# A change to a kernel

A Trainium2 kernel in Tile. Each change is traced through the code before it is run; then its result is given, and at the end why.

## The inputs

From the reference program:

~~~python
D_MODEL = 2048
BATCH = 1
SEQ = 256
DEPTH = 1
EPS = 1e-6
D_MIX = 2 * D_MODEL
CONV_WIDTH = 4
LRU_WIDTH = D_MIX // 2
LRU_HEADS = 16
LRU_HEAD_DIM = LRU_WIDTH // LRU_HEADS
LRU_C = 8.0
SSD_WIDTH = D_MIX - LRU_WIDTH
SSD_HEAD_DIM = 64
SSD_HEADS = SSD_WIDTH // SSD_HEAD_DIM
SSD_GROUPS = 4
HEADS_PER_GROUP = SSD_HEADS // SSD_GROUPS
SSD_STATE = 128
SSD_CHUNK = 128
SSD_GN = SSD_GROUPS * SSD_STATE
XBC_WIDTH = SSD_WIDTH + 2 * SSD_GN
O_LRU_GATE = 0
O_LRU_X = O_LRU_GATE + LRU_WIDTH
O_SSD_Z = O_LRU_X + LRU_WIDTH
O_SSD_XBC = O_SSD_Z + SSD_WIDTH
O_SSD_DT = O_SSD_XBC + XBC_WIDTH
IN_WIDTH = O_SSD_DT + SSD_HEADS
PEER_HEADS = 8
PEER_KEYS = 128
PEER_EXPERTS = PEER_KEYS * PEER_KEYS
PEER_TOPK = 16
PEER_QDIM = 256
PEER_HALF = PEER_QDIM // 2
PEER_BLOCK = 128
kernel_name = "hybrid_rglru_ssd_peer_adaln"
~~~

The reference program's inputs, by name, type and shape:

~~~text
x: float32 [1, 256, 2048]
c: float32 [1, 2048]
w_ada: float32 [1, 2048, 12288]
b_ada: float32 [1, 12288]
norm1_g: float32 [1, 2048]
w_in: float32 [1, 2048, 9248]
lru_conv_w: float32 [1, 4, 2048]
lru_conv_b: float32 [1, 2048]
lru_w_a: float32 [1, 16, 128, 128]
lru_b_a: float32 [1, 16, 128]
lru_w_i: float32 [1, 16, 128, 128]
lru_b_i: float32 [1, 16, 128]
lru_lambda: float32 [1, 2048]
ssd_conv_w: float32 [1, 4, 3072]
ssd_conv_b: float32 [1, 3072]
ssd_dt_bias: float32 [1, 32]
ssd_a_log: float32 [1, 32]
ssd_d: float32 [1, 32]
ssd_norm_g: float32 [1, 2048]
w_out: float32 [1, 4096, 2048]
norm2_g: float32 [1, 2048]
peer_w_q: float32 [1, 2048, 2048]
peer_sub_keys: float32 [1, 8, 2, 128, 128]
peer_u: float32 [1, 16384, 2048]
peer_v: float32 [1, 16384, 2048]
final_norm_g: float32 [2048]
~~~

## The kernel

This version passes the check below. Parts that the changes do not touch are left out, as marked.

~~~python
import math
from contextlib import ExitStack
import concourse.bass as bass
import concourse.tile as tile
from concourse import mybir
from concourse._compat import with_exitstack
FT = mybir.dt.float32
FR = mybir.dt.float32r
F16 = mybir.dt.float16
F8 = mybir.dt.float8e4
U32 = mybir.dt.uint32
I32 = mybir.dt.int32
AF = mybir.ActivationFunctionType
OP = mybir.AluOpType
AX = mybir.AxisListType
T = 256
D = 2048
KD = D // 128
EPS = 1e-6
NE = 73
JD = 48
J1 = 128 - JD
E1 = J1 * 128
GSCALE = 4096.0
# ... lines 25 to 43 stand in the diff
for _n, _w in (("c", 16), ("b_ada", 96), ("g1", 16), ("g2", 16), ("lcw", 64), ("lcb", 16),
               ("lba", 16), ("lbi", 16), ("lam", 16), ("scw", 96), ("scb", 24), ("dtb", 1),
               ("alog", 1), ("dsk", 16), ("sng", 16)):
    COLS[_n] = (_off, _w)
    _off += _w
NCOL = _off
@with_exitstack
def hybrid_kernel(ctx, tc, xT, cols, w_ada, w_in, lru_w, w_o1, w_o2, w_q, keys, u_t, v_t, fng, out):
    nc = tc.nc
    pe, act, dve, pool, sp = nc.tensor, nc.scalar, nc.vector, nc.gpsimd, nc.sync
    ctx.enter_context(tc.manual_schedule())
    const = ctx.enter_context(tc.tile_pool(name="const", bufs=1))
    psum = ctx.enter_context(tc.tile_pool(name="psum", bufs=1, space=bass.MemoryType.PSUM))
    wp = ctx.enter_context(tc.tile_pool(name="wp", bufs=1))
    keep = ctx.enter_context(tc.tile_pool(name="keep", bufs=1))
    mixs = ExitStack()
    mix = mixs.enter_context(tc.tile_pool(name="mix", bufs=1))
    def bank(n):
        return psum.tile([128, 512], FT, name=f"b{n}")
    pair = keep.tile([128, 8, 256], FT, name="X01")
    def xbuf(i):
        return pair[:, 4 * i:4 * i + 4] if i < 2 else keep.tile([128, 4, 256], FT, name=f"X{i}")
    def bc(ap, *shape):
        return ap.to_broadcast(list(shape))
    cc = const.tile([128, NCOL], FT, name="cc")
    sp.dma_start(cc, cols)
    def col(name, i=0, n=1):
        o, w = COLS[name]
        return cc[:, o + i:o + i + n]
    ident = const.tile([128, 128], FT, name="ident")
    mask = mix.tile([128, 128], FT, name="mask")
    ones = const.tile([128, 128], FT, name="ones")
    epsc = const.tile([128, 1], FT, name="epsc")
    dve.memset(ones, 1.0)
    dve.memset(epsc, EPS)
    pool.affine_select(ident, ones, pattern=[[-1, 128]], compare_op=OP.is_equal, fill=0.0,
                       base=0, channel_multiplier=1)
# ... lines 81 to 89 stand in the diff
    korder = KORDER
    items.extend(w_o1[n] for n in range(32))
    items.extend(w_o2[d][:, q * 1024:(q + 1) * 1024] for d in range(8) for q in range(4))
    for q in range(4):
        for n in range(0, NQ, 2):
            items.append(w_q[n:n + 2, :, q * 512:(q + 1) * 512].rearrange("e p c -> p e c"))
    for e in range(NQ, 16):
        for h in range(2):
            items.append(w_q[e][:, h * 1024:(h + 1) * 1024])
    for n in range(J1 // 4):
        for kp in range(8):
            items.append(u_t[4 * n:4 * n + 4, :, kp * 256:(kp + 1) * 256].rearrange("j p c -> p j c"))
    n_alt = len(items)
    items.extend(u_t[J1 + jj][:, h * 1024:(h + 1) * 1024] for jj in range(JD) for h in range(2))
    items.extend(v_t[J1 + jj][:, h * 1024:(h + 1) * 1024] for h in range(2) for jj in range(JD))
    st = {"dma": 0, "split": 0, "use": 0, "lag": 2}
    raws, hls, los = {}, {}, []
    def issue_dma():
        n = st["dma"]
        if n < len(items):
            raws[n] = wp.tile([128, 1024], FT, name="raw", bufs=NRAW)
            o = raws[n]
            if len(items[n].shape) == 3:
                o = o.rearrange("p (e c) -> p e c", e=items[n].shape[1])
            (act if n >= n_alt and n % 2 else sp).dma_start(o, items[n])
            st["dma"] += 1
    def issue_split():
        n = st["split"]
        if n < len(items):
            r = raws.pop(n)
            t = wp.tile([128, 2, 1024], FR, name="hl", bufs=NHL)
            act.activation(t[:, 0], r, AF.Copy)
            hls[n] = t
            st["split"] += 1
            los.append((t, r))
        issue_lo(st["lag"] if n < len(items) else 0)
# ... lines 126 to 134 left out
    bg, bg2, stages, credit = [], [], [[] for _ in range(12)], [0.0]
    def defer(f, d=0):
        stages[d].append(f)
    def mid():
        fs = stages.pop(0)
        stages.append([])
        for f in fs:
            f()
    def bg_pop():
        for q in (bg, bg2):
            if q:
                pf, ef = q.pop(0)[:2]
                if pf:
                    pf()
                if ef:
                    defer(ef)
    def bg_pay(c):
        credit[0] = min(credit[0] + c, 6.0)
        n = 0
        while bg and bg[0][2] <= credit[0]:
            if bg[0][0] and n and not (n == 1 and len(bg[0]) > 3):
                break
            n += 1
            credit[0] -= bg[0][2]
            bg_pop()
    def bg_flush():
        while bg or bg2 or any(stages):
            bg_pop()
            mid()
    def softplus(o, x, t):
        ops = [lambda: dve.scalar_tensor_tensor(t[0], x, -1.0, x, op0=OP.mult, op1=OP.max),
               lambda: act.activation(t[0], t[0], AF.Exp, scale=-1.0),
               lambda: dve.tensor_scalar(t[1], t[0], 2.0, None, op0=OP.add),
# ... lines 168 to 170 left out
               lambda: dve.tensor_scalar(t[2], t[1], 2.0 / 15, 2.0 / 13, op0=OP.mult, op1=OP.add)]
        for d in (11, 9, 7, 5, 3, 1):
            ops.append(lambda: dve.tensor_mul(t[2], t[2], t[1]))
            ops.append(lambda d=d: dve.tensor_scalar(t[2], t[2], 2.0 / d, None, op0=OP.add))
        ops.append(lambda: dve.tensor_mul(t[2], t[2], t[0]))
        ops.append(lambda: dve.scalar_tensor_tensor(o, x, 0.0, t[2], op0=OP.max, op1=OP.add))
        return ops
    cact = const.tile([128, 16], FT, name="cact")
    act.activation(cact, col("c", 0, 16), AF.Silu)
    lsp = mix.tile([128, 16], FT, name="lsp")
    lspn = mix.tile([128, 16], FT, name="lspn")
    tq = mix.tile([128, 5, 16], FT, name="tq")
    nega = mix.tile([128, 1], FT, name="nega")
    act.activation(nega, col("alog"), AF.Exp)
    dve.tensor_scalar(nega, nega, -1.0, None, op0=OP.mult)
    mod = const.tile([128, 6, 16], FT, name="mod")
    ar, aw = {}, {}
    n_a = 64
    cz = mix.tile([128, 16, 32], FT, name="cz", tag="acsr")
    pool.memset(cz, 0.0)
    dve.tensor_copy(cz[:, :, 0], cact)
    arow = keep.tile([128, 2, 512], FT, name="X2")
    def ada_load(n):
        if n < n_a:
            q, r = divmod(n, 16)
            sec, c8 = divmod(r, 8)
            tag = ("L0", "L1", "L2", "L3", "L4", "L5", "L6", "L7", "aa", "aa", "aa")[n % 11]
            ar[n] = mix.tile([128, 2, 512], FT, name="adw", tag=tag, bufs=3 if tag == "aa" else 1)
            o = (1 - sec) * D + q * 512
            sp.dma_start(ar[n], w_ada[c8 * 256:(c8 + 1) * 256, o:o + 512].rearrange("(k p) d -> p k d", p=128))
# ... lines 201 to 221 stand in the diff
        defer(cols_pe)
    def ada_fin(q, sec, p):
        q4 = slice(4 * q, 4 * q + 4)
        ks = range(4 * q, 4 * q + 4)
        dve.tensor_add(mod[:, sec, q4], p[:, :4], col("b_ada", 16 * sec + 4 * q, 4))
        if sec == 0:
            dve.scalar_tensor_tensor(mod[:, 0, q4], mod[:, 0, q4], 1.0, col("g1", 4 * q, 4),
                                     op0=OP.add, op1=OP.mult)
            for k in ks:
                act.activation(xx[:, 0, k, :], xx[:, 1, k, :], AF.Copy, scale=mod[:, 0, k:k + 1])
            return
        for k in ks:
            act.activation(hT[:, k, 0, :], xx[:, 0, k, :], AF.Identity, bias=mod[:, 1, k:k + 1])
        for k in ks:
            dve.scalar_tensor_tensor(hT[:, k, 1, :], xx[:, 0, k, :], mod[:, 1, k:k + 1],
                                     hT[:, k, 0, :].bitcast(FT), op0=OP.add, op1=OP.subtract)
    xx = mix.tile([128, 2, 16, 256], FT, name="xx", tag="Y1")
    for h in range(2):
        sp.dma_start(xx[:, 0, h * 8:(h + 1) * 8, :], xT[:, h * 8:(h + 1) * 8, :])
    for n in range(11):
        ada_load(n)
    for q in range(4):
        act.activation(xx[:, 1, 4 * q:4 * q + 4, :], xx[:, 0, 4 * q:4 * q + 4, :], AF.Square)
    p_ss = bank(5)
    for k in range(16):
        pe.matmul(p_ss[:, :256], ones, xx[:, 1, k, :], start=(k == 0), stop=(k == 15))
    rstd1 = mix.tile([128, 256], FT, name="rstd1", tag="rs")
    act.activation(rstd1, p_ss[:, :256], AF.Sqrt, scale=1.0 / D, bias=epsc)
    dve.reciprocal(rstd1, rstd1)
    for h in range(2):
        dve.tensor_mul(xx[:, 1, 8 * h:8 * h + 8, :], xx[:, 0, 8 * h:8 * h + 8, :],
# ... lines 253 to 279 stand in the diff
            for _ in range(NRAW):
                issue_dma()
        mid()
    issue_split()
    while any(stages):
# ... lines 285 to 297 stand in the diff
    ada = {"dma": 0, "use": 0, "acc": None, "bank": 6}
    adr = {}
    def ada_dma():
        n = ada["dma"]
        if n < len(adq):
            s, h, k = adq[n]
            adr[n] = mix.tile([128, 1024], FT, name="adr", bufs=2)
            o = {2: 2, 3: 4, 4: 3, 5: 5}[s] * D + h * 1024
            sp.dma_start(adr[n], w_ada[k * 128:(k + 1) * 128, o:o + 1024])
            ada["dma"] += 1
    pedue = []
    def pe_due(slot):
        while pedue and pedue[0][0] <= slot:
            pedue.pop(0)[1]()
    def ada_step(slot):
        u = ada["use"]
        if u >= len(adq):
            return
        s, h, k = adq[u]
        w = adr.pop(u)
        if k == 0:
            ada["acc"] = mix.tile([128, 1024], FT, name="adacc", bufs=2)
            dve.tensor_scalar(ada["acc"], w, cact[:, 0:1], None, op0=OP.mult)
        else:
            a = ada["acc"]
            dve.scalar_tensor_tensor(a, w, cact[:, k:k + 1], a, op0=OP.mult, op1=OP.add)
        ada["use"] += 1
        ada_dma()
        if k == 15:
            a = ada["acc"]
            def fin():
                p = bank(ada["bank"])
                for i in range(8):
                    pe.matmul(p[:, i:i + 1], a[:, i * 128:(i + 1) * 128], ones[:, 0:1], start=True, stop=True)
                def add():
                    m = mod[:, s, 8 * h:8 * h + 8]
                    dve.tensor_add(m, p[:, :8], col("b_ada", 16 * s + 8 * h, 8))
                    if s == 3:
                        dve.scalar_tensor_tensor(m, m, 1.0, col("g2", 8 * h, 8), op0=OP.add, op1=OP.mult)
                defer(add)
            pedue.append((slot + 2, fin))
    adt = [0.0]
    def ada_tick(rate, slot):
        adt[0] += rate
        while adt[0] >= 1.0:
            adt[0] -= 1.0
            ada_step(slot)
    y_ssd = None
    y_lru = {}
    L = [f"L{i}" for i in range(8)]
    def conv(o, ps, w, bcol, after=None):
        act.activation(o, ps, AF.Identity, scale=w[3], bias=bcol)
        def taps():
            for d in (1, 2, 3):
                dve.scalar_tensor_tensor(o[:, d:], ps[:, :T - d], w[3 - d], o[:, d:], op0=OP.mult, op1=OP.add)
            if after:
                defer(after)
        defer(taps)
    def silu2(o, u, x, scale, on_pool):
# ... lines 357 to 359 left out
        def pool_fin():
            pool.tensor_tensor(t, t, x, op=OP.mult)
            pool.tensor_tensor(o, t, x, op=OP.add)
        defer(pool_fin if on_pool else lambda: dve.scalar_tensor_tensor(o, t, 1.0, x, op0=OP.add, op1=OP.mult))
    def split_to(hi, lo, src):
        act.activation(hi, src, AF.Copy)
        dve.tensor_sub(lo, src, hi.bitcast(FT))
    def wide(ps, w, kk, x, k):
        c = slice(kk * 128, (kk + 1) * 128)
        pe.matmul(ps, w[:, 0, c], x[:, k].rearrange("p a b -> p (a b)"), start=(k == 0), stop=False,
                  skip_group_check=True)
        pe.matmul(ps[:, :256], w[:, 1, c], x[:, k, 0], start=False, stop=(k == 15), skip_group_check=True)
    def halves(o, ps):
        act.activation(o, ps[:, 256:], AF.Copy)
        dve.tensor_tensor(o, ps[:, :256], o, op=OP.add)
    S = {}
    identr = mix.tile([128, 128], FR, name="identr")
    act.activation(identr, ident, AF.Copy)
    hcw = mix.tile([128, 96], FT, name="hcw")
    hcb = mix.tile([128, 24], FT, name="hcb")
    hsng = mix.tile([128, 16], FT, name="hsng")
    for o, n, w in ((hcw, "scw", 96), (hcb, "scb", 24), (hsng, "sng", 16)):
        dve.tensor_scalar(o, col(n, 0, w), 0.5, None, op0=OP.mult)
    def dt_evac(ps):
        t1 = mix.tile([128, 4, 256], FT, name="dtt1", tag=L[0])
        t2 = mix.tile([128, 4, 256], FT, name="dtt2", tag=L[1])
        x, o, acs = t1[:, 3], t2[:, 0], t1[:, 2]
        dve.tensor_scalar(x, ps, col("dtb"), None, op0=OP.add)
        ops = softplus(o, x, [t1[:, i] for i in range(3)])
        def part(a, b):
            def go():
                for f in ops[a:b]:
                    f()
            return go
        def scan():
            dve.tensor_scalar(t1[:, 0], o, nega, None, op0=OP.mult)
            dve.memset(t1[:, 1], 1.0)
            for c in range(2):
                s = slice(c * 128, (c + 1) * 128)
                dve.tensor_tensor_scan(acs[:, s], t1[:, 1, s], t1[:, 0, s], 0.0, op0=OP.mult, op1=OP.add)
            S["ar"] = ar = mix.tile([128, 2, 256], FR, name="acsr")
            act.activation(ar[:, 0], acs, AF.Copy)
            defer(lambda: dve.tensor_sub(ar[:, 1], acs, ar[:, 0].bitcast(FT)))
        def scan2():
            act.activation(t2[:, 2, :128], acs[:, :128], AF.Exp, scale=-1.0, bias=acs[:, 127:128])
            defer(lambda: dve.tensor_mul(t2[:, 2, :128], t2[:, 2, :128], o[:, :128]))
        def cols_pe():
            S["pc"] = bank(6)[:, :160].rearrange("p (a b) -> p a b", a=5)
            for i, src in enumerate((acs[:32, :128], acs[:32, 128:], o[:32, :128], o[:32, 128:],
                                     t2[:32, 2, :128])):
                pe.transpose(S["pc"][:, i, :], src, ident[:32, :32])
        def cols_ew():
            S["cols"] = mix.tile([128, 5, 32], FT, name="scols")
            act.activation(S["cols"], S["pc"], AF.Copy)
        for n, f in ((0, part(0, 1)), (1, part(1, 2)), (2, part(2, 6)), (4, part(6, 9)), (5, part(9, 12)),
                     (6, part(12, 15)), (7, part(15, 18)), (8, part(18, 21)), (9, scan), (10, scan2)):
            defer(f, n)
        bg.extend([(None, None, 0), (cols_pe, cols_ew, 0)])
    def lam_ops():
        t = [tq[:, i] for i in range(3)]
        ops = softplus(tq[:, 4], tq[:, 3], t)
        def part(k, a, b):
            def go():
                if k == 0:
                    dve.tensor_scalar(tq[:, 3], col("lam", 0, 16), -1.0, None, op0=OP.mult)
                for f in ops[a:b]:
                    f()
                if k == 3:
                    dve.tensor_scalar(lsp, tq[:, 4], 8.0, None, op0=OP.mult)
                    dve.tensor_scalar(lspn, tq[:, 4], -8.0, None, op0=OP.mult)
            return go
        return [(None, part(0, 0, 1), 0), (None, part(1, 1, 2), 0), (None, part(2, 2, 11), 0),
                (None, part(3, 11, 21), 0)]
    def ssd_steps(g):
# ... lines 434 to 436 left out
        def a_pe():
            for c in range(2):
                Z["a", c] = b = bank(6 + c)
                for i in range(4):
                    pe.transpose(b[:, i * 128:(i + 1) * 128], xs[:, i, c * 128:(c + 1) * 128], ident)
        def a_ew():
            cl = S["cols"]
            Z["xdt"] = mix.tile([128, 2, 512], FT, name="xdt", tag=L[2])
            Z["xs"] = mix.tile([128, 2, 512], FT, name="xdest", tag=L[4])
# ... lines 446 to 449 left out
        def b_pe():
            b = bank(5)
# ... lines 452 to 456 left out
        def b_ew():
            Z["t"] = t = mix.tile([128, 3, 128], FT, name="cbt", tag=L[5])
            act.activation(t[:, 2], Z["b6"], AF.Copy)
            dve.tensor_tensor(t[:, 0:2], Z["b7"].rearrange("p (c l) -> p c l", c=2),
                              bc(mask[:, None, :], 128, 2, 128), op=OP.mult)
        def st_pe():
            Z["st"] = bank(6)
            pe.matmul(Z["st"], Z["t"][:, 2], Z["xs"][:, 0], start=True, stop=True)
        def st_ew():
            act.activation(Z["xs"][:, 1], Z["st"], AF.Copy)
        def r_pe(m):
            R[m] = bank(3 + m % 2)
# ... lines 469 to 473 left out
        def r_ew(m):
            cl = S["cols"]
            rv = R[m].rearrange("p (h c l) -> p h c l", h=2, c=2)
            if m % 2 == 0:
                Z["D"] = mix.tile([128, 2, 512], FT, name="Dm", tag="aa", bufs=3)
# ... lines 479 to 490 left out
        def y_pe(m):
            Y[m] = b = bank(5 + 2 * (m % 2))
# ... lines 493 to 498 left out
        def y_ew(m):
            if m == 0:
                Z["y"] = mix.tile([128, 4, 256], FT, name="yv", tag=L[0])
                Z["sq"] = mix.tile([128, 4, 256], FT, name="sqv", tag=L[1])
            y = Z["y"][:, m]
            dve.scalar_tensor_tensor(y, xs[:, m], col("dsk", 4 * g + m), Y[m][:, :256], op0=OP.mult, op1=OP.add)
            pool.tensor_tensor(y, y, zs[:, m], op=OP.mult)
            def sq():
                act.activation(Z["sq"][:, m], y, AF.Square)
                if m:
                    defer(lambda: pool.tensor_tensor(Z["sq"][:, 0], Z["sq"][:, 0], Z["sq"][:, m], op=OP.add))
            defer(sq)
        def h_pe():
            Z["h"] = bank(6)
            pe.matmul(Z["h"][:, :256], ones, Z["sq"][:, 0], start=True, stop=True)
        def h_ew():
            Z["rs"] = rs = mix.tile([128, 256], FT, name="rstd", tag="rs")
            act.activation(rs, Z["h"][:, :256], AF.Sqrt, scale=1.0 / 2048, bias=epsc)
# ... lines 517 to 522 stand in the diff
                for m in range(2):
                    act.activation(o[m][:, :, 0], sq[:, 2 * m:2 * m + 2], AF.Copy)
            def lo():
                for m in range(2):
                    dve.tensor_sub(o[m][:, :, 1], sq[:, 2 * m:2 * m + 2], o[m][:, :, 0].bitcast(FT))
            for m in range(4):
                dve.scalar_tensor_tensor(sq[:, m], Z["y"][:, m], hsng[:, 4 * g + m:4 * g + m + 1], Z["rs"],
                                         op0=OP.mult, op1=OP.mult)
            defer(hi)
            defer(lo, 1)
        def seq(*fs):
            def go():
                for f in fs:
                    if isinstance(f, tuple):
                        f[0](f[1])
# ... lines 538 to 544 stand in the diff
                   (seq((r_pe, 3), (y_pe, 1)), seq((m_ew, 2), (r_ew, 3), (y_ew, 1)), 0),
                   (seq((y_pe, 2)), seq((m_ew, 3), (y_ew, 2)), 0),
                   (seq((y_pe, 3)), seq((y_ew, 3)), 0),
                   (None, None, 0), (h_pe, h_ew, 0)])
    LR = {"w": {}, "gg": {}}
    def lru_gates(b, i):
        h = 4 * b + i
        xc = LR["xc"][:, i]
        Z = {}
        def g_pe():
            w = LR["w"].pop(h)
            Z["p"] = p = bank(4 - (i + GD) % 2)
            for s in range(2):
                pe.matmul(p[:, s * 256:(s + 1) * 256], w[:, s], xc, start=True, stop=True)
            lru_w_load()
        def g_ew():
            if i == 0:
# ... lines 562 to 570 left out
    def lru_scan(b):
        def s1():
# ... lines 573 to 577 left out
            def s2():
                dve.scalar_tensor_tensor(m, hh, 1.0, m, op0=OP.add, op1=OP.mult)
# ... lines 580 to 582 left out
            defer(s2)
            defer(s3, 1)
        def s4():
            for i in range(4):
                dve.tensor_tensor_scan(LR["h"][:, i], LR["a"][:, i], LR["gx"][:, i], 0.0,
                                       op0=OP.mult, op1=OP.add)
        return [(None, s1, 0), (None, lambda: defer(s4, 1), 0)]
    def lru_out(b):
# ... lines 591 to 594 left out
        def o2():
            for q in range(2):
                n = 2 * b + q
                y_lru[n] = mix.tile([128, 2, 2, 256], FR, name="ylru", tag=L[n])
                act.activation(y_lru[n][:, :, 0], t[:, 2 * q:2 * q + 2], AF.Copy)
            def lo():
                for q in range(2):
                    y = y_lru[2 * b + q]
                    dve.tensor_sub(y[:, :, 1], t[:, 2 * q:2 * q + 2], y[:, :, 0].bitcast(FT))
            defer(lo)
        return [(None, None, 0)] * (0 * (b == 0)) + ([(None, lambda: (o1(), defer(o2, 1)), 0)] if b in (0,1) else [(None, o1, 0), (None, o2, 0)])
    nw = 0
    def lru_w_load():
        nonlocal nw
        if nw < 16:
            t = mix.tile([128, 2, 128], FT, name="wai", bufs=2)
            sp.dma_start(t, lru_w[nw])
# ... lines 612 to 620 stand in the diff
            dt_evac(ps)
            bg2.extend([(None, None, 0)] * 12 + lam_ops())
        elif e >= 48:
            after = None
            if e >= 64:
                g = e % 4
                if e < 68:
                    S["BC"] = S["BCs"][:, g % 2]
                    for n, t in enumerate(("xs", "zs")):
                        S[t] = (mix.tile([128, 4, 256], FT, name=t) if g == 3 else
                                xbuf(2 * (g % 2) + n))
                o = S["BC"][:, (e - 64) // 4]
            else:
                i = e % 4
                g = (e - 48) // 4
                o = S["xs"][:, i]
                if i == 3:
# ... lines 638 to 640 left out
        elif e >= 32:
            i = e % 4
            o = S["zs"][:, i]
            if ps.shape[1] == 512:
                halves(o, ps)
                defer(lambda: silu2(o, o, o, 0.5, False))
            else:
                silu2(o, ps, ps, 0.5, False)
        elif e >= 16:
            b, i = divmod(e - 16, 4)
            if i == 0:
                LR["xc"] = mix.tile([128, 4, 256], FT, name="xct", tag="aa", bufs=3)
            conv(LR["xc"][:, i], ps, [col("lcw", (e - 16) * 4 + i_) for i_ in range(4)], col("lcb", e - 16))
            bg2.extend([(None, None, 0)] * (GD * (e == 16)) + [lru_gates(b, i)])
            if i == 3:
                bg2.extend(lru_scan(b) + lru_out(b))
        else:
            b, i = divmod(e, 4)
            if i == 0:
                LR["gg"][b] = mix.tile([128, 4, 256], FT, name="ggt", tag=(L[3], L[7], L[6], "aa")[b],
                                    bufs=3 if b == 3 else 1)
            if ps.shape[1] == 512:
                halves(LR["gg"][b][:, i], ps)
            else:
                act.activation(LR["gg"][b][:, i], ps, AF.Copy)
    act.activation(rstd1[:, 0:1], epsc, AF.Exp)
    st["lag"] = 1
    issue_lo(0)
    mid()
    mid()
# ... lines 671 to 678 stand in the diff
        two = e < 16 or 32 <= e < 48
        if not two:
            ps = ps[:, :256]
        for h in range(2):
            w = take()
            for kk in range(8):
                k = 8 * h + kk
                wh = w[:, 0, kk * 128:(kk + 1) * 128]
                wl = w[:, 1, kk * 128:(kk + 1) * 128]
                if two:
                    wide(ps, w, kk, hT, k)
                    continue
                pe.matmul(ps, wh, hT[:, k, 0, :], start=(k == 0), stop=False)
                pe.matmul(ps, wh, hT[:, k, 1, :], start=False, stop=False)
                pe.matmul(ps, wl, hT[:, k, 0, :], start=False, stop=(k == 15))
            issue_split()
            mid()
            if h == 0 and slot > 0:
                ada_tick(ADA_SSD if e >= 32 else ADA_LRU, slot)
        if e == 62:
# ... lines 699 to 705 stand in the diff
    x2 = {}
    def x_load(i):
        x2[i] = xbuf(i)
        sp.dma_start(x2[i], xT[:, 4 * i:4 * i + 4, :])
    ssq = mix.tile([128, 256], FT, name="ssq", tag="acsr")
    x2d = ctx.enter_context(tc.tile_pool(name="x2d", bufs=1, space=bass.MemoryType.DRAM)).tile(
        [T, D], FT, name="x2d")
    def x2_evac(k, o, sq):
        xk = x2[k // 4][:, k % 4]
        dve.scalar_tensor_tensor(xk, o, mod[:, 2, k:k + 1], xk, op0=OP.mult, op1=OP.add)
        act.activation(sq, xk, AF.Square)
    def x2_rows(tb, q):
        P = {}
        def r_pe():
            P[0] = b = bank(6 + tb)
            for i in range(4):
                k = 4 * q + i
                pe.transpose(b[:, i * 128:(i + 1) * 128], x2[k // 4][:, k % 4, tb * 128:(tb + 1) * 128], ident)
        def r_ew():
            t = mix.tile([128, 512], FT, name="xrow", tag="aa", bufs=3)
            act.activation(t, P[0], AF.Copy)
            sp.dma_start(x2d[tb * 128:(tb + 1) * 128, q * 512:(q + 1) * 512], t)
        return r_pe, r_ew, 0
    def sqo(d):
        return mix.tile([128, 256], FT, name="sqo", tag=("xs", "zs")[d % 2])
    mid()
    ada["bank"] = 2
    ob = [bank(n) for n in (5, 7, 6, 1)]
    for n, k in enumerate(korder):
        w = take()
        y = y_ssd[:, k - 16] if k >= 16 else y_lru[k // 2][:, k % 2]
        for d in range(8):
# ... lines 738 to 740 left out
            pe.matmul(o, wh, y[:, 0], start=(n == 0 and d % 2 == 0), stop=False, skip_group_check=True)
            pe.matmul(o, wh, y[:, 1], start=False, stop=False, skip_group_check=True)
            pe.matmul(o, wl, y[:, 0], start=False, stop=(n == 31), skip_group_check=True)
        issue_split()
        mid()
        if n % 2 == 0:
            bg_pop()
        ada_tick(ADA_OUT, slot)
        pe_due(slot)
        slot += 1
# ... lines 751 to 754 left out
    def ev0(d):
        def go():
            for e in (d, d + 1):
                sq = sqo(e) if e else ssq
                x2_evac(e, ob[e // 2][:, (e % 2) * 256:(e % 2) * 256 + 256], sq)
                if e:
                    pool.tensor_tensor(ssq, ssq, sq, op=OP.add)
        return go
    for d in range(4):
        defer(ev0(2 * d), d)
    ada["bank"] = 5
    p_ss = bank(0)
    sqs = {}
    def ev1(d, o):
        sqs[d] = sqo(d)
        xk = x2[d // 4][:, d % 4]
        dve.scalar_tensor_tensor(xk, o[:, 256:], mod[:, 2, d:d + 1], xk, op0=OP.mult, op1=OP.add)
        x2_evac(d, o[:, :256], sqs[d])
        if d < 15:
            pool.tensor_tensor(ssq, ssq, sqs[d], op=OP.add)
    for d in range(8, 16):
        ps = bank(3 + d % 2)
        for q in range(4):
            w = take()
            for kk in range(8):
                k = korder[8 * q + kk]
                y = y_ssd[:, k - 16] if k >= 16 else y_lru[k // 2][:, k % 2]
                wh = w[:, 0, kk * 128:(kk + 1) * 128]
                wl = w[:, 1, kk * 128:(kk + 1) * 128]
                st_, sp_ = q == 0 and kk == 0, q == 3 and kk == 7
                pe.matmul(ps, wh, y.rearrange("p a b -> p (a b)"), start=st_, stop=False, skip_group_check=True)
                pe.matmul(ps[:, :256], wl, y[:, 0], start=False, stop=sp_, skip_group_check=True)
            issue_split()
            mid()
            if q == 3 and d == 15:
                pe.matmul(p_ss[:, :256], ones, ssq, start=True, stop=False)
            if q == 1:
                bg_pop()
            if d < 15:
                ada_tick(ADA_OUT, slot)
            pe_due(slot)
            slot += 1
        if d < 15:
            defer(lambda d=d, ps=ps: ev1(d, ps))
        if d == 8:
            bg.extend(x2_rows(tb, q) for q in range(2) for tb in range(2))
        elif d == 12:
            bg.extend(x2_rows(tb, 2) for tb in range(2))
        elif d == 14:
            act.activation(lsp[:, 0:1], epsc, AF.Sqrt)
    ev1(15, ps)
    assert ada["use"] == len(adq) and not pedue and not any(stages) and not bg
    last = [x2_rows(tb, 3) for tb in range(2)]
    last[0][0]()
    last[1][0]()
    pe.matmul(p_ss[:, :256], ones, sqs[15], start=False, stop=True)
    issue_lo(0)
    rstd2 = mix.tile([128, 256], FT, name="rstd2", tag="rs")
    act.activation(rstd2, p_ss[:, :256], AF.Sqrt, scale=1.0 / D, bias=epsc)
    dve.reciprocal(rstd2, rstd2)
    h2 = keep.tile([128, 16, 2, 256], FR, name="H")
    ht = {}
    def h2_t(k):
        if k < 16:
            if k % 4 == 0:
                ht[k // 4] = mix.tile([128, 4, 256], FT, name="adr", bufs=2)
# ... lines 821 to 828 left out
    for k in range(16):
        t = ht[k // 4][:, k % 4]
        if k % 2 and k > 2:
            act.activation(t, t, AF.Identity, scale=mod[:, 3, k:k + 1], bias=mod[:, 4, k:k + 1])
            act.activation(h2[:, k, 0], t, AF.Copy)
            h2_t(k + 2)
            dve.tensor_sub(h2[:, k, 1], t, h2[:, k, 0].bitcast(FT))
        else:
            act.activation(h2[:, k, 0], t, AF.Identity, bias=mod[:, 4, k:k + 1])
            h2_t(k + 2)
            dve.scalar_tensor_tensor(h2[:, k, 1], t, mod[:, 4, k:k + 1], h2[:, k, 0].bitcast(FT),
                                     op0=OP.add, op1=OP.subtract)
    for f in last:
        f[1]()
    mixs.close()
    pr = ctx.enter_context(tc.tile_pool(name="pr", bufs=1))
# ... lines 845 to 847 left out
    def tile_h2(p, pay=0.0, after=None):
        for h in range(2):
            w = take()
            for kk in range(8):
                wide(p, w, kk, h2, 8 * h + kk)
            issue_split()
            mid()
# ... lines 855 to 877 left out
    def gbank():
        gbk.append(gbk.pop(0))
        return bank(gbk[-1])
    NEG = -3.0e38
    TK = []
    for tb in range(2):
        a = s1.tile([128, 1800], FT, name=f"ts{tb}")
        TK.append(dict(v16=a[:, 0:256].rearrange("p (e k) -> p e k", e=16),
# ... lines 886 to 893 left out
    def sub_steps(hq):
        P = {}
        def s_pe():
            for tb in range(2):
                P[tb] = b = gbank()
# ... lines 899 to 902 left out
        def s_ew():
            for tb in range(2):
                act.activation(sub[tb][:, 4 * hq:4 * hq + 4, :],
                               P[tb].rearrange("p (a b) -> p a b", a=4), AF.Copy)
# ... lines 907 to 916 left out
        def mkcand():
            for tb in range(2):
# ... lines 919 to 922 left out
                dve.tensor_tensor(o, bc(vv[:, :, 0, :, None], 128, 2, 16, 16),
                                  bc(vv[:, :, 1, None, :], 128, 2, 16, 16), op=OP.add)
# ... lines 925 to 929 left out
    def fin_steps():
        P = {}
# ... lines 932 to 944 left out
        def soft2():
            for tb in range(2):
                dve.tensor_reduce(TK[tb]["sm"], TK[tb]["tv"], axis=AX.X, op=OP.add)
# ... lines 948 to 963 left out
        def dec_b(tb, s, u):
            hs = slice(4 * u, 4 * u + 4)
            return lambda: dve.tensor_reduce(TK[tb]["ij"][:, s, hs], oh_v(s)[:, hs], axis=AX.X, op=OP.add)
        def t_pe():
            for tb in range(2):
                P[tb] = p = gbank()
                k = TK[tb]
                for i, src in enumerate((k["ij"][:, 0], k["ij"][:, 1], k["tv"])):
                    pe.transpose(p[:, i * 128:(i + 1) * 128], src.rearrange("p h k -> p (h k)"), ident)
        def t_ew():
            for tb in range(2):
                p = P[tb]
                s = slice(tb * 128, (tb + 1) * 128)
                e, x = big[tb][:, 0:128], big[tb][:, 128:256]
                act.activation(e, p[:, 0:128], AF.Copy)
                act.activation(gT[:, s], p[:, 256:384], AF.Copy)
                act.activation(iT[:, s], p[:, 0:128], AF.Copy)
                act.activation(jT[:, s], p[:, 128:256], AF.Copy)
                act.activation(gH[:, 0, s], p[:, 256:384], AF.Copy, scale=GSCALE)
                dve.scalar_tensor_tensor(e, p[:, 128:256], 128.0, e, op0=OP.mult, op1=OP.add)
                dve.tensor_copy(eV[:, s], e)
                dve.tensor_scalar(x, e, float(E1), float(1 << 22), op0=OP.is_ge, op1=OP.mult)
                dve.tensor_tensor(e, e, iotat[:, s], op=OP.add)
                dve.tensor_tensor(eW[:, s], e, x, op=OP.add)
                dve.scalar_tensor_tensor(gH[:, 1, s], p[:, 256:384], GSCALE, gH[:, 0, s], op0=OP.mult, op1=OP.subtract)
        dec = []
        for tb, sl in ((0, 0), (0, 1), (1, 0), (1, 1)):
            dec.append([(None, dec_a(tb, sl, u), 1.6) for u in range(2)])
            dec.append([(None, dec_b(tb, sl, u), 1.2) for u in range(2)])
# ... lines 993 to 995 left out
    def q_evac(e, p):
        if e < NQ:
            act.activation(qT[:, e, :], p, AF.Copy)
        else:
            halves(qT[:, e, :], p)
        if e % 4 == 3:
            bg.extend([(None, None, 1.6)] * (e == 3) + sub_steps(e // 4))
        if e == 15:
            bg.extend(fin_steps())
            bg.append((None, lambda: [onehot() for _ in range(3)], 5.0))
            bg.extend(g_step(n) for n in range(32))
    gt = {"n": 0, "ld": 0}
    def gate2_load():
        n = gt["ld"]
        gt["ld"] += 1
        if n < 64:
            q, k = divmod(n, 16)
            gt[n] = ads[:, 2 * (n % 2):2 * (n % 2) + 2].rearrange("p a b -> p (a b)")
            sp.dma_start(gt[n], w_ada[k * 128:(k + 1) * 128, 5 * D + q * 512:5 * D + (q + 1) * 512])
    def gate2_tick():
# ... lines 1016 to 1018 left out
        q, k = divmod(n, 16)
# ... lines 1020 to 1023 left out
        if k == 0:
            gt["a"] = (pr.tile([128, 512], FT, name="adgx", tag="xt") if q % 2 else
                       s1.tile([128, 512], FT, name="adga"))
            dve.tensor_scalar(gt["a"], w, cact[:, 0:1], None, op0=OP.mult)
        else:
            dve.scalar_tensor_tensor(gt["a"], w, cact[:, k:k + 1], gt["a"], op0=OP.mult, op1=OP.add)
        gt["n"] += 1
        if k == 15:
            a = gt["a"]
            def fin():
# ... lines 1034 to 1036 left out
                defer(lambda: dve.tensor_add(mod[:, 5, 4 * q:4 * q + 4], p[:, :4], col("b_ada", 80 + 4 * q, 4)))
            pedue.append((gt["slot"] + 2, fin))
    pq = [bank(2 + n) for n in range(NQ // 2)]
    for q in range(4):
        w = [take() for _ in range(NQ // 2)]
        for kk in range(4):
            k = 4 * q + kk
            for e in range(NQ):
                ps = pq[e // 2][:, (e % 2) * 256:(e % 2) * 256 + 256]
                c = slice((e % 2) * 512 + kk * 128, (e % 2) * 512 + (kk + 1) * 128)
                first = k == 0 and e % 2 == 0
                pe.matmul(ps, w[e // 2][:, 0, c], h2[:, k, 0], start=first, stop=False, skip_group_check=True)
                pe.matmul(ps, w[e // 2][:, 0, c], h2[:, k, 1], start=False, stop=False, skip_group_check=True)
                pe.matmul(ps, w[e // 2][:, 1, c], h2[:, k, 0], start=False, stop=(k == 15), skip_group_check=True)
        for _ in range(NQ // 2):
            issue_split()
    for e in range(NQ):
        defer(lambda e=e: q_evac(e, pq[e // 2][:, (e % 2) * 256:(e % 2) * 256 + 256]), e // 2)
    for e in range(NQ, 16):
        p = bank(4 + e % 2)
        tile_h2(p, 1.5)
        defer(lambda e=e, p=p: q_evac(e, p))
    Wt = []
    gpend, oq = [], [0]
    def onehot():
# ... lines 1062 to 1074 left out
        gpend.append((a, o))
    def g_step(n):
        P = {}
        def g_pe():
            a, o = gpend.pop(0)
            P[0] = pv = gbank()[:, :NG * JD].rearrange("p (t j) -> p t j", t=NG)
# ... lines 1081 to 1083 left out
        def g_ew():
            if not Wt:
                Wt.extend(pr.tile([128, JD // 2, 256], FT, name="Wt", tag=f"W{b}") for b in range(2))
            onehot()
            for b in range(2):
                j = slice(b * JD // 2, (b + 1) * JD // 2)
                act.activation(Wt[b][:, :, n * NG:(n + 1) * NG].rearrange("p j t -> p t j"), P[0][:, :, j],
                               AF.Copy, scale=1.0 / GSCALE)
# ... lines 1092 to 1095 left out
    def u_quad(n, pay):
        ps = [bank(2 * (n % 2) + tb) for tb in range(2)]
        for kp in range(8):
            w = take().rearrange("p s (j k i) -> p s j k i", j=4, k=2)
            for kk in range(2):
                k = 2 * kp + kk
                for tb in range(2):
                    o = ps[tb].rearrange("p (j i) -> p j i", j=4)
                    hh, hl_ = (h2[:, k, i, tb * 128:(tb + 1) * 128] for i in range(2))
                    pe.matmul(o, hh, w[:, 0, :, kk], start=(k == 0), stop=False)
                    pe.matmul(o, hl_, w[:, 0, :, kk], start=False, stop=False)
                    pe.matmul(o, hh, w[:, 1, :, kk], start=False, stop=(k == 15))
            issue_split()
            mid()
            bg_pay(pay)
            it = 8 * n + kp
            first = {8 * NU - 44: 0, 8 * NU - 36: 1, 8 * NU - 28: 2, 8 * NU - 20: 3,
                     8 * NU - 7: 4, 8 * NU - 5: 5, 8 * NU - 3: 6, 8 * NU - 1: 7}.get(it)
            if first is not None:
                rows_first(first)
            pe_due(it)
            if it >= 22 and it % 2 == 0:
                gt["slot"] = it
                gate2_tick()
        def evac():
            t = keep.tile([128, 2, 512], FT, name="X2")
            for tb in range(2):
                act.activation(t[:, tb], ps[tb], AF.Copy)
            def store():
                (act if n == J1 // 4 - 1 else sp).dma_start(ad[:, n * 512:(n + 1) * 512].rearrange("(b p) e -> p b e", b=2), t)
            defer(store)
        defer(evac)
# ... lines 1128 to 1136 left out
    def v_gather(n):
        q, g = divmod(n, 4)
# ... lines 1139 to 1151 left out
    def w_make(q):
# ... lines 1153 to 1156 left out
        tb, m = divmod(q, 32)
# ... lines 1158 to 1160 left out
    def v_quad(q):
        tb, m = divmod(q, 32)
        if m == 0:
            for c in range(4):
                sb[c] = bank(c)
        for c in range(4):
            for g in range(4):
                x = 32 + 32 * (4 * (q % NW) + g) - m
                pe.matmul(sb[c][32 * g:32 * g + 32, :], Wz[:, x:x + 32], vs[4 * (q % 2) + g][:, c * 512:(c + 1) * 512],
                          start=(m == 0), stop=(m == 31), skip_group_check=True)
# ... lines 1171 to 1174 left out
    late = []
    def sparse():
        q = sq["n"]
        if q < 64:
# ... lines 1179 to 1185 left out
            late.append(lambda: w_make(q + 1))
    def tick():
        sq["it"] += 1
        n = sq["it"]
        while late:
            late.pop(0)()
# ... lines 1192 to 1202 left out
    def u_slot(jj):
        p = bank(4 + jj % 2)
        tile_h2(p, after=tick)
        def ev():
            if not xt:
                xt.append(pr.tile([128, 2, 256], FT, name="xt"))
# ... lines 1209 to 1211 left out
            def gelu():
                act.activation(t, t, AF.Gelu_apprx_tanh)
                defer(lambda: dve.tensor_tensor(w, w, t, op=OP.mult))
            defer(gelu)
        defer(ev)
    def wsplit():
        n = vst["q"]
        if n < len(vq):
            h, jj = vq[n]
            b, r = divmod(jj, JD // 2)
            if n == 0:
                xw.append(keep.tile([128, 2, 2, 256], FR, name="X2"))
# ... lines 1224 to 1227 left out
    def v_slot(h, jj):
        if jj == 0:
            for n in range(4):
                ob[n] = bank(4 + (n + 2) % 4)
# ... lines 1232 to 1247 left out
        mid()
# ... lines 1249 to 1257 left out
    def merge(tb, c, ps):
# ... lines 1259 to 1261 left out
        dve.tensor_tensor(a, a, ps, op=OP.add)
# ... lines 1263 to 1265 left out
    def final(tb):
# ... lines 1267 to 1271 left out
        dve.tensor_reduce(q, rf[:, tb, 0:4], axis=AX.X, op=OP.add)
        act.activation(q, q, AF.Sqrt, scale=1.0 / D, bias=epsc)
        dve.reciprocal(q, q)
        for c in (2, 3):
            s = slice(c * 512, (c + 1) * 512)
            dve.scalar_tensor_tensor(a[:, s], a[:, s], q, fn[:, s], op0=OP.mult, op1=OP.mult)
            if c == 2:
                act.activation(a[:, :1024], a[:, :1024], AF.Copy, scale=q)
# ... lines 1280 to 1290 left out
    NU = J1 // 4
    for n in range(NU):
        if n == 1:
            gbk[:] = [6, 7, 4, 5]
        if n == NU - 1:
# ... lines 1296 to 1298 left out
            qp.append(ctx.enter_context(tc.tile_pool(name="qp", bufs=1)))
# ... lines 1300 to 1302 left out
            act.activation(g2r, g2p, AF.Copy)
# ... lines 1304 to 1307 left out
    mid()
    mid()
    mid()
# ... lines 1311 to 1320 left out
    mid()
    mid()
# ... lines 1323 to 1325 left out
def _layout(inp):
# ... lines 1327 to 1356 left out
    wi[:, :a("w_in").shape[2]] = a("w_in")[0]
    f["w_in"] = C(wi.reshape(16, 128, NE, 128).transpose(2, 1, 0, 3).reshape(NE, 128, D)[ETILES])
# ... lines 1359 to 1367 left out
    return {k: C(v) for k, v in f.items()}
def kernel(**inputs):
# ... lines 1370 to 1374 left out
    arrays = {f"in_{k}": v for k, v in _layout(inputs).items()}
    args = {k[3:]: nc.dram_tensor(k, v.shape, _mybir.dt.from_np(v.dtype), kind="ExternalInput").ap()
            for k, v in arrays.items()}
    o = nc.dram_tensor("out_0", (T, D), FT, kind="ExternalOutput").ap()
    with _tile.TileContext(nc) as tc:
        hybrid_kernel(tc, args["xT"], args["cols"], args["w_ada"], args["w_in"],
# ... lines 1381 to 1384 left out
~~~

## The check

Each version is built for the chip and then run in the instruction-level simulator with its race detector on. The run must end, and the outputs must be finite and agree with the reference within bounds. A version can fail by a data race, a semaphore race, a deadlock, NaN or inf, wrong values, a read of memory that it has not written, or a refusal by the build. The simulator fills memory that was never written with NaN and refuses most reads of bytes that still belong to an earlier tile. Tile gives a tile its slot at its first write; tiles of one tag take their slots in the order in which the code first writes them, while other ready work may be reordered; a deadlock over slots is found when the kernel is built.

## Change 1, to the kernel above

~~~diff
--- before.py
+++ after.py
@@ -25,19 +25,35 @@
 NRAW = 4
 NHL = 4
 GD = 3
-ADA_SSD, ADA_LRU, ADA_OUT = 0.65, 1.1, 0.74
-N0 = 12
+ADA_SSD, ADA_LRU, ADA_OUT = 0.86, 1.1, 0.74
+N0 = 18
+NP = 6
+PASSES = [["P0", "G0", "G1", "P1", "G2", "P2", "G3", "P6", "P3", "G4", "P4", "G5", "G6", "P5", "G7", "P7"],
+          ["P0", "G0", "G1", "P6", "P1", "G2", "P2", "G3", "P8", "P8", "G4", "P3", "G5", "P4", "G6", "P5", "G7", "P7"],
+          ["P0", "G0", "G1", "P6", "P1", "G2", "P2", "G3", "P8", "P3", "G4", "P4", "G5", "G6", "P5", "G7", "P7"],
+          [f"P{_n}" for _n in range(N0 // 2)]]
+def pass_items():
+    done = [0] * (N0 // 2)
+    for p in PASSES:
+        o = []
+        for x in p:
+            n = int(x[1])
+            if x[0] == "P":
+                o.append((done[n], n))
+                done[n] += 1
+            else:
+                o.append((None, n))
+        yield o
 NQ = 4
 NG = 8
-ETILES = [72]
-for _g in range(4):
+ADA_DVE = (0, 4, 5)
+ETILES = [72, 64, 32, 0, 68, 1, 48, 2, 33, 49, 50, 34, 51, 35, 3, 65, 36, 37, 69, 52, 38, 53, 54, 39, 55]
+for _g in range(2, 4):
     ETILES += [64 + _g, 32 + 4 * _g, 68 + _g, 48 + 4 * _g, 33 + 4 * _g, 49 + 4 * _g, 50 + 4 * _g,
                34 + 4 * _g, 51 + 4 * _g, 35 + 4 * _g]
-ETILES += [3, 16, 17, 18, 19, 20, 21, 22, 4, 5, 6, 7, 23]
+ETILES += [16, 17, 18, 19, 20, 21, 22, 4, 5, 6, 7, 23]
 for _g in range(2, 4):
     ETILES += [4 * _g + _i for _i in range(4)] + [16 + 4 * _g + _i for _i in range(4)]
-for _n, _p in enumerate((3, 5, 7)):
-    ETILES.insert(_p, _n)
 KORDER = list(range(16, 32)) + list(range(16))
 COLS = {}
 _off = 0
@@ -81,9 +97,10 @@
     pool.affine_select(mask, ones, pattern=[[1, 128]], compare_op=OP.is_ge, fill=0.0,
                        base=0, channel_multiplier=-1)
     items = []
-    for q in range(4):
-        for n in range(0, N0, 2):
-            items.append(w_in[n:n + 2, :, q * 512:(q + 1) * 512].rearrange("e p c -> p e c"))
+    for p in pass_items():
+        for q, n in p:
+            if q is not None:
+                items.append(w_in[2 * n:2 * n + 2, :, q * 512:(q + 1) * 512].rearrange("e p c -> p e c"))
     for n in range(N0, NE):
         for h in range(2):
             items.append(w_in[n][:, h * 1024:(h + 1) * 1024])
@@ -201,21 +218,31 @@
     def ada_group(n):
         q, r = divmod(n, 8)
         sec, c4 = divmod(r, 4)
-        if c4 == 0:
-            aw["b"] = bank(6 + sec)
         w = [ar.pop(2 * n + i) for i in range(2)]
-        for g in range(4):
-            pe.matmul(aw["b"][32 * g:32 * g + 32, :], cz[:, 4 * c4 + g, :], w[g // 2][:, g % 2],
-                      start=(c4 == 0), stop=(c4 == 3), skip_group_check=True)
+        if r in ADA_DVE:
+            a = arow[:, sec]
+            for g in range(4):
+                c, x = cact[:, 4 * c4 + g:4 * c4 + g + 1], w[g // 2][:, g % 2]
+                if c4 == 0 and g == 0:
+                    dve.tensor_scalar(a, x, c, None, op0=OP.mult)
+                else:
+                    dve.scalar_tensor_tensor(a, x, c, a, op0=OP.mult, op1=OP.add)
+        else:
+            first = r - 1 in ADA_DVE
+            if first:
+                aw["b"] = bank(7)
+            for g in range(4):
+                pe.matmul(aw["b"][32 * g:32 * g + 32, :], cz[:, 4 * c4 + g, :], w[g // 2][:, g % 2],
+                          start=first, stop=(c4 == 3), skip_group_check=True)
         for i in range(2):
             ada_load(2 * n + 11 + i)
         if c4 == 3:
             defer(lambda b=aw["b"]: ada_row(q, sec, b))
     def ada_row(q, sec, b):
         a = arow[:, sec]
-        act.activation(a, b, AF.Copy)
+        dve.tensor_add(a, b, a)
         def cols_pe():
-            p = bank(6 + sec)
+            p = bank(7)
             for i in range(4):
                 pe.matmul(p[:, i:i + 1], a[:, i * 128:(i + 1) * 128], ones[:, 0:1], start=True, stop=True)
             defer(lambda: ada_fin(q, sec, p))
@@ -253,27 +280,39 @@
                        bc(rstd1[:, None, :], 128, 8, 256))
     hT = keep.tile([128, 16, 2, 256], FR, name="H")
     b0 = {}
-    def w_pass(q, n, done=None, late=False):
+    def part(n):
+        j = 2 * (n - NP)
+        return xx[:, 0, j:j + 2, :].rearrange("p a b -> p (a b)")
+    def w_pass(q, n, first, last, done=None, late=False):
         w = take()
+        if first:
+            b0[n] = bank(n if n < NP else n - NP if done else NP)
+        b = b0[n]
         for i in range(2):
-            e = 2 * n + i
-            if q == 0 and i == 0:
-                b0[n] = bank(n)
-            ps = b0[n][:, i * 256:(i + 1) * 256]
+            ps = b[:, i * 256:(i + 1) * 256]
             for kk in range(4):
                 k, c = 4 * q + kk, slice(i * 512 + kk * 128, i * 512 + (kk + 1) * 128)
-                pe.matmul(ps, w[:, 0, c], hT[:, k, 0, :], start=(k == 0 and i == 0), stop=False,
+                pe.matmul(ps, w[:, 0, c], hT[:, k, 0, :], start=(first and kk == 0 and i == 0), stop=False,
                           skip_group_check=True)
                 pe.matmul(ps, w[:, 0, c], hT[:, k, 1, :], start=False, stop=False, skip_group_check=True)
-                pe.matmul(ps, w[:, 1, c], hT[:, k, 0, :], start=False, stop=(k == 15), skip_group_check=True)
+                pe.matmul(ps, w[:, 1, c], hT[:, k, 0, :], start=False, stop=(last and kk == 3),
+                          skip_group_check=True)
             if i and not late:
                 issue_split()
             mid()
             if done:
-                done(e, ps)
+                done(2 * n + i, ps)
+        if last and not done:
+            def save(b=b, o=part(n), add=n in saved):
+                if add:
+                    dve.tensor_add(o, b, o)
+                else:
+                    act.activation(o, b, AF.Copy)
+            saved.add(n)
+            defer(save)
         if late:
             issue_split()
-    n2 = N0 // 2
+    saved = set()
     for n in range(8):
         ada_group(n)
         if n == 2:
@@ -285,13 +324,18 @@
         mid()
     for _ in range(3):
         issue_split()
-    for q in range(3):
-        for n, gs in enumerate(((0, 1), (2,), (3, 4), (5,), (6, 7))):
-            w_pass(q, n)
-            for g in gs:
-                ada_group(8 * (q + 1) + g)
-        mid()
-        w_pass(q, n2 - 1, late=True)
+    passes = list(pass_items())
+    for p in range(3):
+        for j, (q, n) in enumerate(passes[p]):
+            if q is None:
+                ada_group(8 * (p + 1) + n)
+            elif n < NP:
+                w_pass(q, n, q == 0, False)
+            else:
+                at = [x for x in passes[p] if x[0] is not None and x[1] == n]
+                if j == len(passes[p]) - 1:
+                    mid()
+                w_pass(q, n, (q, n) == at[0], (q, n) == at[-1], late=j == len(passes[p]) - 1)
         while any(stages):
             mid()
     adq = [(s, h, k) for s in (2, 3, 4) for h in range(2) for k in range(16)]
@@ -517,6 +561,9 @@
             defer(lambda: dve.reciprocal(rs, rs))
             defer(i_ew, 1)
         def i_ew():
+            nonlocal y_ssd
+            if y_ssd is None:
+                y_ssd = mix.tile([128, 16, 2, 256], FR, name="yssd", tag="Y1")
             sq = Z["sq"]
             o = [y_ssd[:, 4 * g + m:4 * g + m + 2] for m in (0, 2)]
             def hi():
@@ -538,7 +585,9 @@
                     else:
                         f()
             return go
-        bg.extend([(None, None, 0), (a_pe, a_ew, 0),
+        if g == 3:
+            bg.append((None, None, 0))
+        bg.extend([(a_pe, a_ew, 0),
                    (seq(b_pe, (r_pe, 0)), seq(b_ew, (r_ew, 0)), 0),
                    (seq(st_pe, (r_pe, 1)), seq((m_ew, 0), st_ew, (r_ew, 1)), 0),
                    (seq((r_pe, 2), (y_pe, 0)), seq((m_ew, 1), (r_ew, 2), (y_ew, 0)), 0),
@@ -612,9 +661,7 @@
             LR["w"][nw] = t
             nw += 1
     def evac(e, ps):
-        nonlocal y_ssd
         if e == 72:
-            y_ssd = mix.tile([128, 16, 2, 256], FR, name="yssd", tag="Y1")
             S["BCs"] = mix.tile([128, 2, 2, 256], FT, name="BCs", tag=L[6])
             S["tmp"] = mix.tile([128, 4, 256], FT, name="stmp", tag=L[7])
             S["nt"] = 0
@@ -671,8 +718,15 @@
     mid()
     for _ in range(2):
         ada_dma()
-    for n in range(n2):
-        w_pass(3, n, lambda e, ps: defer(lambda: evac(ETILES[e], ps)))
+    def first_evac(e, ps):
+        n, i = divmod(e, 2)
+        if n >= NP:
+            dve.tensor_add(ps, part(n)[:, i * 256:(i + 1) * 256], ps)
+        evac(ETILES[e], ps)
+    for q, n in passes[3]:
+        w_pass(q, n, n >= NP, True, lambda e, ps: defer(lambda: first_evac(e, ps)))
+        if n >= NP:
+            bg_pop()
     slot = 0
     for e in ETILES[N0:]:
         ps = bank(slot % 3)
@@ -699,7 +753,7 @@
             for _ in range(2):
                 lru_w_load()
         bg_pop()
-        ada["bank"] = 6 if slot >= 44 else (slot + 2) % 3
+        ada["bank"] = 6 if slot >= 38 else (slot + 2) % 3
         pe_due(slot)
         defer(lambda e=e, ps=ps: evac(e, ps))
         slot += 1
~~~

### Trace

1. The diff, hunk by hunk.
 - Constants: `N0` 12→18, `NP`=6, `PASSES`, `pass_items`, `ADA_DVE`=(0,4,5), `ADA_SSD` 0.86, new `ETILES`.
 - Items: first w_in loads follow `pass_items`.
 - `ada_group`/`ada_row`: groups 0, 4, 5 accumulate on DVE into `arow`; PE partials and column sums use bank 7 only.
 - `w_pass`: pairs 6..8 go through bank 6 and are saved in `xx[:, 0]` (`part`); the last pass uses banks 0..2.
 - Pass loops follow `passes`.
 - `y_ssd` (tag Y1) moves from `evac(72)` to `i_ew`.
 - `ssd_steps` loses its leading empty step except for g=3.
 - `first_evac` adds the saved part into PSUM; `bg_pop` is called for pairs 6..8.
 - Ada bank threshold 44→38.

2. Pass tables. P0..P5 occur once in each pass. P6 and P7 occur in all four. P8 occurs 0+2+1+1 times. So each pair gets q=0..3 once. P8 in pass 1 takes q=0 and q=1; hT for q=1 finishes in pass 0, whose tail flushes with `while any(stages): mid()`. P8 q=2 comes in pass 2 and q=3 in pass 3. Items and `take()` follow the same list.

3. ETILES. 25 + 20 + 12 + 16 = 73. 3 now sits at index 14, 16..23 and 4..7 appear once each, and 66 starts index 25. No tile is missing or doubled. Within each group 64+g precedes its conv and z tiles.

4. Ada arithmetic. r=0 starts `arow[:,0]` with `tensor_scalar`; r=1 has `r - 1 in ADA_DVE`, so it starts bank 7; r=2, 3 accumulate. For sec 1, r=4 starts `arow[:,1]`, r=5 adds to it, r=6 starts the bank and r=7 stops. Chunk index 4*c4+g matches the two 256-row tiles. The DVE partial spreads over partitions and the PE rows sit at 32g; `dve.tensor_add(a, b, a)` joins them and the ones-matmul sums over partitions, so the total is right. The four g outputs fill four quadrants, each with its own start.

5. Does bank 7 get a new tile before the old one's last reader is written? Startup: n=3 mid runs `ada_row`, n=4 `cols_pe`, n=5 `ada_fin`, and n=6 opens the new bank. Pass 0: G3, then P6's two mids run row and columns, P3's first mid runs `ada_fin`, and G6 follows later. Pass 1: P8, P8 do the same; pass 2: P8, P3. After G7 an extra `mid()` and P7's two mids finish the chain. `arow[:,0]` is rewritten only at the next pass's G0, after the flush. Closed.

6. Bank 6 and `part`. In pass 0 P6 is both `at[0]` and `at[-1]`, so it starts, stops and defers `save`; P7 takes bank 6 long after that. In pass 1 the two P8 calls share `b0[8]`, and only the second saves. `add=n in saved` is bound before `saved.add(n)`, so the first save is an ACT copy and later ones add on DVE with one PSUM input. The parts cover `xx[:,0,0:2]`, `2:4` and `4:6`. k 0..3 are dead after q=0's hT; k 4, 5 are dead after pass 0, and part(8) is first written in pass 1. No live input is overwritten and no unwritten part is read.

7. Pass 3. P6..P8 open banks 0..2 with start on kk=0, i=0. The Trainium skill says start clears the bits of the whole bank, so i=1's first matmul overwrites, as needed. Old bank 0 holds e=0, 1, evacuated at mids 2 and 3 with conv taps at mid 4; P6 comes after mid 12. `first_evac` runs after the i=1 matmuls are written for the first half. Its DVE write is fp32 with a single PSUM input, and the same-bank accesses lie within one tile, which Tile serializes. Main slots 0, 1, 2 reuse banks 0, 1, 2: indices 12/13 end by mid 16 and slot 0 begins after 18; index 17 ends by mid 20 and slot 2 begins after 22.

8. Is the `dt` data ready for the earlier pops? `dt_evac` runs at mid 2; `scan2` at mid 13, its multiply at mid 14. The pop after P6 is empty; the pop after P7 (mid 16) is `cols_pe`; `cols_ew` is mid 17; `a_pe` pops after mid 18.

9. Does `a_pe` come before xs is finished, now that the empty step is gone? Tile 51 (index 12) evacuates at mid 14, taps at 15, a following silu at 16 with its finish at 17; `a_pe` follows mid 18. Nine pops then run from P8 to slot 7. Tile 55 is index 24, slot 6, evacuated in slot 7; the pop of slot 7 is still group 0's `h_pe`, so `a_pe` falls in slot 8, after both of its mids. Group 2: tile 59 in slot 15, `a_pe` in 17. Group 3: tile 63 in slot 25, evacuated in 26, where the queue is empty; the kept empty step moves `a_pe` to 27. The lines that call `ssd_steps` are left out; being queued at evacuation is the reading that fits this extra step.

10. Bank 3/4 between SSD and LRU. Tile 16 is slot 27, evacuated in 28; three empty steps put gate 0 (bank 3) in slot 31. Group 3's r_pe(2) on bank 3 is slot 30, its r_ew slot 31's first mid; r_pe(3) on bank 4 is slot 31. This is the earlier relative alignment. Had the queueing come one slot later, r_pe(2) and gate 0 would meet on bank 3; the hidden line leaves that small doubt.

11. `y_ssd`. Part(8) is last read in slot 0's first mids (19). `y_ssd` is first written by `hi` after group 0's `h_ew` in slot 8. Both tiles are 32 KiB with tag Y1, so the order is right. `nonlocal y_ssd` binds to the `None` set earlier. BCs halves: 66 writes half 0 from slot 8 on, past group 0's last `m_ew` in slot 5.

12. Ada count. 26×0.86 + 28×1.1 = 53.16, plus 60×0.74 = 44.4, total 97.56 ≥ 96, so the assertion holds; the last step is at d=14, q=1, due at q=3. Bank at the finishes: use 16 at slot 19, due 21, bank 2; use 32 at slot 35, due 37, bank 0, free until slot 39; use 48 at slot 50, due 52, bank 6, which `h_pe` (slot 35) has left. Later finishes use bank 2 and then 5, as set.

13. Legality and deadlock. The new DVE operands are fp32, with [128,1] scalars. No tile is added, so space does not grow. Each added wait points at an instruction written earlier, and adw slots are reloaded only after their DVE or PE readers are written. No cycle appears.

14. Weighing: no fault found. The riskiest access is `part(n)` under Y1, closed by `if y_ssd is None:` in `i_ew`, which runs well after the last read; the next is the bank 3 alignment, closed by the three empty steps before gate 0. The forecast is a pass.

Verdict before the run: it passes the check (chance of passing: 87 in 100).

### Result

The version passed the check. It also gave the right result on a Trainium2 chip.

## Why change 1 passed

A near version deadlocked:

~~~text
DeadlockException: Deadlock detected!
Tile adr_4479 (needed by I-4480, InstDMACopy from kernel.py::350) is waiting for a slot of tag 'adr' (without tag= or offset=, a tile's tag is its name) of pool 'mix' (bufs=2); all of that tag's slots are held by adr_4310, adr_4393.
Tile Dm_4460 (needed by I-4461, InstActivation from kernel.py::527) is waiting for a slot of tag 'aa' of pool 'mix' (bufs=3); all of that tag's slots are held by Dm_4294, xct_3905, xct_4210.
Tile b4_4503 (needed by I-4504, InstMatmult from kernel.py::516) is waiting for a slot of tag 'b4' (without tag= or offset=, a tile's tag is its name) of pool 'psum' (bufs=1); all of that tag's slots are held by b4_4431.
[cut]
~~~

From that version to this one:

~~~diff
--- before.py
+++ after.py
@@ -586,5 +586,7 @@
                         f()
             return go
-        bg.extend([(None, None, 0), (a_pe, a_ew, 0),
+        if g == 3:
+            bg.append((None, None, 0))
+        bg.extend([(a_pe, a_ew, 0),
                    (seq(b_pe, (r_pe, 0)), seq(b_ew, (r_ew, 0)), 0),
                    (seq(st_pe, (r_pe, 1)), seq((m_ew, 0), st_ew, (r_ew, 1)), 0),
@@ -724,5 +726,5 @@
     for q, n in passes[3]:
         w_pass(q, n, n >= NP, True, lambda e, ps: defer(lambda: first_evac(e, ps)))
-        if n in (6, 8):
+        if n >= NP:
             bg_pop()
     slot = 0
~~~

The easiest place to break is the `aa` tag of pool `mix`: `Dm`, `xct` and others share three slots. The rule, from the code and the message: a slot frees only after its tile's last reader, so, when all three are taken, a first write must not precede the last readers of all three tiles in the code if each of those readers waits, directly or through other engines, for work behind that write.

In this version group 3's `a_pe` pops at slot 27, the slot that computes tile 16, as in the earlier kernel (slot 33 for both). Its two `Dm` tiles are first written in slots 29 and 31, the first `xct` in 28. The second `xct`, in slot 32, takes the first `Dm`'s slot, whose last reader, `y_pe(1)`, was popped in slot 31.

The near version had `if n in (6, 8):`, one pop fewer, and an extra empty step in groups 0, 1 and 2. Group 3 came four slots later, `a_pe` at 31. `xct_4210` came in slot 32, before `Dm_4294` in 33, so `Dm_4460` in slot 35 met three held slots, as the message says. `y_pe(1)` and gate 3's `g_ew` were written after it. `b4_4503` fits `r_pe(3)`, waiting likely for gate 3's bank. `if n >= NP:` and `if g == 3:` remove the four slots. Either edit alone: not run.

The trace in hindsight. The forecast was right. Steps 9 and 10 decided it by fixing group 3 at `a_pe` slot 27 and gate 0 at slot 31. The gap is in step 13: "No cycle appears" was written without counting tag `aa`, where the near version deadlocked; step 10 named only banks 3 and 4. Step 9 rested on left-out lines for when `ssd_steps` is called. The passing run fits its reading, since a start one slot later would write the second `xct` before `y_pe(1)`, with `aa` likely full. The near version's ids, `xct_4210` before `Dm_4294` before `Dm_4460`, fit the slot count too.

To carry over. When a change moves deferred steps against the tile loop, list slot by slot the first writes of every shared tag and check that the last reader of the tile being replaced is written earlier, not only that the PSUM banks alternate.
